# A change to a kernel

A Trainium2 kernel in Tile. Each change is traced through the code before it is run; then its result is given, and at the end why.

## The inputs

From the reference program:

~~~python
D_MODEL = 1024
BATCH = 1
SEQ = 256
DEPTH = 2
D_FF = 2816
HEAD_DIM = 64
N_Q_HEADS = 16
N_KV_HEADS = 2
Q_PER_KV = N_Q_HEADS // N_KV_HEADS
ATTN_WIDTH = N_Q_HEADS * HEAD_DIM
KV_WIDTH = N_KV_HEADS * HEAD_DIM
WINDOW = 128
ATTN_BLOCK = 128
SGU_CHUNK = 128
SGU_GROUPS = 8
SGU_GROUP_CH = 128
SGU_WIDTH = SGU_GROUPS * SGU_GROUP_CH
IN_SPLIT_SIZES = (ATTN_WIDTH, KV_WIDTH, KV_WIDTH, SGU_WIDTH, SGU_WIDTH, D_MODEL, D_MODEL)
IN_WIDTH = sum(IN_SPLIT_SIZES)
IN_SPLIT_POINTS = tuple(int(p) for p in np.cumsum(IN_SPLIT_SIZES)[:-1])
RMS_EPS = 1e-6
LN_EPS = 1e-5
MASK_VALUE = -1e30
kernel_name = "hybrid_swa_sink_gmlp_macaron_sandwich"
_drawn_inputs = setup_inputs
def setup_inputs(seed: int = 0) -> dict:
    key = jax.random.key(seed)
    ks = iter(jax.random.split(key, 32))
    f32 = jnp.float32
    def nrm(shape, fan_in, scale=1.0):
        return jax.random.normal(next(ks), shape, f32) * (scale * fan_in ** -0.5)
    def gain(shape):
        return 1.0 + 0.05 * jax.random.normal(next(ks), shape, f32)
    L, D = DEPTH, D_MODEL
    return {
        "x": jax.random.normal(next(ks), (BATCH, SEQ, D), f32),
        "ffn1_pre_g": gain((L, D)),
        "ffn1_w1": nrm((L, D, 2 * D_FF), D),
        "ffn1_w2": nrm((L, D_FF, D), D_FF),
        "ffn1_post_g": gain((L, D)),
        "mix_pre_g": gain((L, D)),
        "w_in": nrm((L, D, IN_WIDTH), D),
        "attn_sinks": 0.5 * jax.random.normal(next(ks), (L, N_Q_HEADS), f32),
        "sgu_ln_g": gain((L, SGU_WIDTH)),
        "sgu_ln_b": 0.02 * jax.random.normal(next(ks), (L, SGU_WIDTH), f32),
        "sgu_w": nrm((L, SGU_GROUPS, SGU_CHUNK, SGU_CHUNK), SGU_CHUNK, 0.5),
        "sgu_b": gain((L, SGU_GROUPS, SGU_CHUNK)),
        "w_attn_branch": nrm((L, ATTN_WIDTH, D), ATTN_WIDTH),
        "w_sgu_branch": nrm((L, SGU_WIDTH, D), SGU_WIDTH),
        "w_out": nrm((L, D, D), D),
        "mix_post_g": gain((L, D)),
        "ffn2_pre_g": gain((L, D)),
        "ffn2_w1": nrm((L, D, 2 * D_FF), D),
        "ffn2_w2": nrm((L, D_FF, D), D_FF),
        "ffn2_post_g": gain((L, D)),
    }
def setup_inputs(seed=0):
    import zlib
    import numpy as np
    out = dict(_drawn_inputs(seed))
    spreads = {}
    factors = {'attn_sinks': 4.665, 'sgu_ln_g': 3.855, 'sgu_ln_b': 8.0}
    for name, (base, spread) in spreads.items():
        noise = np.random.default_rng([zlib.crc32(name.encode()), seed]).standard_normal(out[name].shape)
        drawn = base * np.exp(spread * noise) if base else spread * noise
        out[name] = __import__('jax').numpy.asarray(drawn.astype(out[name].dtype))
    for name, factor in factors.items():
        out[name] = (out[name] * factor).astype(out[name].dtype)
    return out
~~~

## The kernel

This version passes the check below. Parts that the changes do not touch are left out, as marked.

~~~python
from contextlib import ExitStack
import concourse.bass as bass
import concourse.tile as tile
from concourse import mybir
from concourse._compat import with_exitstack
from concourse.masks import make_identity
F32 = mybir.dt.float32
F32R = mybir.dt.float32r
I32 = mybir.dt.int32
AF = mybir.ActivationFunctionType
ALU = mybir.AluOpType
PSUM = bass.MemoryType.PSUM
P = 128
D = 1024
KD = D // P
S = 256
NT = S // P
F = 2816
FC = F // P
FA = 4
DEPTH = 2
NH = 16
NKV = 2
HD = 64
G = 8
RMS_EPS = 1e-6
LN_EPS = 1e-5
MASK = -1e30
RING = 9
RAW = 4
STAG = 4
AHEAD = 7
HOLD = 4
LEAD = (9, 7, 5, 2)
LEAD_MIX = (6, 5, 4, 2)
AMONG = {1: "m8", 3: "n8"}
TURN = 1
TURN1 = 1
CUT = 128
WARM = (11, 8)
ATTEND = (14, 17, 20, 24, 27, 29)
GATING = (8, 10, 8, 11)
@with_exitstack
def trunk(ctx: ExitStack, tc: tile.TileContext, a: dict, out: bass.AP):
    nc = tc.nc
    def pool(name, bufs, **kw):
        return ctx.enter_context(tc.tile_pool(name=name, bufs=bufs, **kw))
    const = pool("const", 1)
    rawp = pool("raw", RAW)
    ring = pool("ring", RING)
    xtp = pool("xt", 1)
    m8 = pool("m8", 6)
    n8 = pool("n8", 2)
    t4 = pool("t4", 2)
    t2 = pool("t2", 6)
    kvp = pool("kv", 1)
    gp = pool("gp", 2)
# ... lines 58 to 63 left out
    def new(p, shape, tag, dt=F32, **kw):
        ids[0] += 1
        return p.tile(shape, dt, tag=tag, name=f"{tag}_{ids[0]}", **kw)
    def f(ap):
        return ap.bitcast(F32)
    def flat(ap):
        return ap.rearrange("p a b -> p (a b)")
    class Stream:
        def __init__(self):
            self.src, self.where = [], []
            self.raw, self.split = {}, {}
            self.loaded = self.ready = 0
            self.free = RING
        def add(self, src, where="ring"):
            self.src.append(src)
            self.where.append(where)
            return len(self.src) - 1
        def load(self, n):
            while self.loaded < min(n, len(self.src)):
                u = self.loaded
                self.raw[u] = new(rawp, [P, 1024], "raw")
                nc.sync.dma_start(self.raw[u], self.src[u])
                self.loaded += 1
        def upto(self, n, spare=0):
            while self.ready < min(n, len(self.src)):
                u = self.ready
                if self.where[u] == "ring":
                    if self.free <= spare:
                        return
                    self.free -= 1
                self.load(u + 1)
                if self.where[u] == "ring":
                    h, lo = new(ring, [P, 1024], "wh", F32R), new(ring, [P, 1024], "wl", F32R)
                else:
                    at = self.where[u]
                    both = new({"m8": m8, "n8": n8}[at], [P, 2, 1024], at, F32R)
                    h, lo = both[:, 0, :], both[:, 1, :]
                raw = self.raw.pop(u)
                nc.scalar.copy(h, raw)
                nc.vector.tensor_tensor(out=lo, in0=raw, in1=f(h), op=ALU.subtract)
                self.split[u] = (h, lo)
                self.ready += 1
                self.load(u + 1 + RAW)
        def __getitem__(self, u):
            self.upto(u + 1)
            return self.split[u]
        def done(self, u):
            self.free += self.where[u] == "ring"
    st = Stream()
    def split(h, lo, src):
        nc.scalar.copy(h, src)
        nc.vector.tensor_tensor(out=lo, in0=src, in1=f(h), op=ALU.subtract)
    def halves():
        return [slice(h * 512, (h + 1) * 512) for h in range(2)]
    def square(parts, h, src):
        junk = new(t2, [P, 512], "t2")
        nc.scalar.activation(junk, src, AF.Square, accum_out=parts[:, h:h + 1])
    def rsqrt(sums):
        ys, ws = [], []
        for v, k in sums:
            y = new(tiny, [P, 1], "ry")
            nc.vector.tensor_scalar(out=y.bitcast(I32), in0=v.bitcast(I32), scalar1=-0.5,
                                    scalar2=float(0x5F3759DF + (k << 23)), op0=ALU.mult, op1=ALU.add)
            ys.append(y)
        for v, k in sums:
            w = new(tiny, [P, 1], "rw")
            nc.vector.tensor_scalar(out=w, in0=v, scalar1=-0.5 / 4.0 ** k, scalar2=None, op0=ALU.mult)
            ws.append(w)
        for _ in range(3):
            ts = []
            for y, w in zip(ys, ws):
                t = new(tiny, [P, 1], "rt")
                nc.vector.scalar_tensor_tensor(out=t, in0=y, scalar=w, in1=y, op0=ALU.mult, op1=ALU.mult)
                ts.append(t)
            for i, t in enumerate(ts):
                y = new(tiny, [P, 1], "ry")
                nc.vector.scalar_tensor_tensor(out=y, in0=t, scalar=1.5, in1=ys[i], op0=ALU.add, op1=ALU.mult)
                ys[i] = y
        return ys
    def total(parts):
        v = new(tiny, [P, 1], "rv")
        nc.vector.scalar_tensor_tensor(out=v, in0=parts[:, 0:1], scalar=D * RMS_EPS, in1=parts[:, 1:2],
                                       op0=ALU.add, op1=ALU.add)
        return v
    def bank():
        return new(mm, [P, 512], "mm")
    def transpose4(src, c0):
        ps = bank().rearrange("p (a b) -> p a b", a=4)
        for k in range(4):
            nc.tensor.transpose(ps[:, k, :], src[:, (c0 + k) * P:(c0 + k + 1) * P], ident)
        return ps
    def rows_of(t):
        return slice(t * P, (t + 1) * P)
    def gain(name, l):
        g = new(gp, [P, D], "gain")
        nc.sync.dma_start(g, a[name][l:l + 1, :].partition_broadcast(P))
        return g
    def diagonal(rs):
        n = len(rs)
        dg = new(t2, [P, n, P], "t2")
        for i, r in enumerate(rs):
            nc.vector.tensor_scalar(out=dg[:, i, :], in0=ident, scalar1=r, scalar2=None, op0=ALU.mult)
        return dg
    def spread(dg):
        n = dg.shape[1]
        ps = bank()[:, 0:n * P]
        nc.tensor.matmul(ps, ones, flat(dg), start=True, stop=True)
        rb = new(t2, [P, n, P], "t2")
        nc.scalar.copy(flat(rb), ps)
        return rb
    def bc4(ap):
        return ap.unsqueeze(1).to_broadcast([P, 4, P])
    def passes(o, sh, sl, wh, wl, which, start, stop):
        every = ((sh, wh), (sh, wl), (sl, wh))
        for i in which:
            nc.tensor.matmul(o, every[i][0], every[i][1], start=start and i == 0, stop=stop and i == 2)
    def feature_major(o, u, ah, al):
        wh, wl = st[u]
        for k in range(KD):
            ks = slice(k * P, (k + 1) * P)
            nc.tensor.matmul(o, wh[:, ks], ah[:, k, :], start=(k == 0), stop=False)
            nc.tensor.matmul(o, wh[:, ks], al[:, k, :], start=False, stop=False)
            nc.tensor.matmul(o, wl[:, ks], ah[:, k, :], start=False, stop=(k == KD - 1))
        st.done(u)
    def feature_pair(o, u, both):
        wh, wl = st[u]
        wide = [(o, wh, flat(both[:, k]), k) for k in range(KD)]
        narrow = [(o[:, 0:S], wl, both[:, k, 0, :], k) for k in range(KD)]
        todo = wide[:-1] + narrow + wide[-1:]
        for i, (out_, w, x, k) in enumerate(todo):
            nc.tensor.matmul(out_, w[:, k * P:(k + 1) * P], x, start=(i == 0), stop=(i == len(todo) - 1))
        st.done(u)
    class FirstFFN:
        def __init__(self, l, i, early=()):
            self.units = list(early)
            for u in range(len(early), 8):
                self.units.append(st.add(a[f"ffn{i}_w1"][l, u], "m8" if u < HOLD else "ring"))
            self.o = [None, None]
        def begin(self, t):
            self.o[t] = [bank(), bank()]
        def steps(self, t, xth, xtl):
            def one(half, k, which=(0, 1, 2)):
                h, lo = st[self.units[half * 4 + k // 2]]
                ws = slice(k % 2 * 512, (k % 2 + 1) * 512)
                passes(self.o[t][half], xth[:, k, rows_of(t)], xtl[:, k, rows_of(t)], h[:, ws], lo[:, ws],
                       which, k == 0, k == KD - 1)
                if t == 1 and k % 2 and 2 in which:
                    st.done(self.units[half * 4 + k // 2])
            hi = [lambda k=k: one(0, k, (0, 1)) for k in range(4)]
            lo = [lambda k=k: one(0, k, (2,)) for k in range(4)]
            rest = [lambda h=h, k=k: one(h, k, (0, 1, 2)) for h in range(2) for k in range(4 * (1 - h), KD)]
            return hi, lo, rest, one
# ... lines 216 to 226 left out
            def turn():
                split(hts[0][0][:, 0:FA, rows_of(t)], hts[0][1][:, 0:FA, rows_of(t)], transpose4(hh, 0))
            return turn
    class FirstMix:
        def __init__(self, l):
            self.units = [st.add(a["w_in"][l, u], "m8" if u < HOLD else "ring") for u in range(10)]
            self.o = [None, None]
            self.kv = [None, None]
        def begin(self, t):
            self.o[t] = [bank(), bank()]
        def steps(self, t, xth, xtl):
            def one(k, which):
                h, lo = st[self.units[k]]
                for i in which:
                    for o, b in zip(self.o[t], halves()):
                        passes(o, xth[:, k, rows_of(t)], xtl[:, k, rows_of(t)], h[:, b], lo[:, b],
                               (i,), k == 0, k == KD - 1)
                if t == 1 and 2 in which:
                    st.done(self.units[k])
            def two(k):
                if k == 0:
                    self.kv[t] = bank()
                h, lo = st[self.units[8 + k // 4]]
                ws = slice(k % 4 * 256, (k % 4 + 1) * 256)
                passes(self.kv[t][:, 0:256], xth[:, k, rows_of(t)], xtl[:, k, rows_of(t)], h[:, ws], lo[:, ws],
                       (0, 1, 2), k == 0, k == KD - 1)
                if t == 1 and k % 4 == 3:
                    st.done(self.units[8 + k // 4])
            hi = [lambda k=k: one(k, (0, 1)) for k in range(4)]
            lo = [lambda k=k: one(k, (2,)) for k in range(4)]
            rest = [lambda k=k: one(k, (0, 1, 2)) for k in range(4, KD)] + [lambda k=k: two(k) for k in range(KD)]
            return hi, lo, rest
        late = 6
        def finish(self, t, r, kv):
            vs, vv, kth, ktl, lng, lnb = kv
            sc = 1.0 if r is None else r
            o2 = self.kv[t]
            kd = new(t2, [P, NKV, 2, HD], "t2")
            ksrc = o2[:, P:2 * P].rearrange("p (g d) -> p g d", g=NKV)
            for i in range(2):
                nc.vector.tensor_scalar(out=kd[:, :, i, :], in0=ksrc, scalar1=sc, scalar2=None, op0=ALU.mult)
            for o, b in zip(self.o[t], halves()):
                nc.scalar.activation(vs[:, t, b], o, AF.Gelu, scale=sc)
            vsrc = o2[:, 0:P].rearrange("p (g d) -> p g d", g=NKV)
            nc.scalar.activation(vv[:, t, :, 0, :], vsrc, AF.Copy, scale=sc)
            nc.vector.scalar_tensor_tensor(out=vv[:, t, :, 1, :], in0=vsrc, scalar=sc,
                                           in1=f(vv[:, t, :, 0, :]), op0=ALU.mult, op1=ALU.subtract)
            def turn():
                kp = bank()[:, 0:NKV * P].rearrange("p (a b) -> p a b", a=NKV)
                for g in range(NKV):
                    nc.tensor.transpose(kp[:, g, :], kd[:, g, :, :].rearrange("p r d -> p (r d)"), ident)
                nc.scalar.copy(kth[:, :, rows_of(t)], kp)
                for r in range(2):
                    b = slice(r * HD, (r + 1) * HD)
                    nc.vector.tensor_tensor(out=ktl[r][b, :, rows_of(t)], in0=kp[b], in1=f(kth[b, :, rows_of(t)]),
                                            op=ALU.subtract)
                sums = new(tiny2, [P, 2, 6], "st")
                for h in range(2):
                    nc.vector.bn_stats(sums[:, h, :], vs[:, t, h * 512:(h + 1) * 512])
                mv = new(tiny2, [P, 2], "mv")
                nc.vector.bn_aggr(mv, sums.rearrange("p a b -> p (a b)"))
                ve = new(tiny, [P, 1], "rv")
                nc.vector.tensor_scalar(out=ve, in0=mv[:, 1:2], scalar1=LN_EPS, scalar2=None, op0=ALU.add)
                rs, = rsqrt([(ve, 0)])
                nc.vector.tensor_scalar(out=vs[:, t, :], in0=vs[:, t, :], scalar1=mv[:, 0:1], scalar2=rs,
                                        op0=ALU.subtract, op1=ALU.mult)
                nc.gpsimd.tensor_tensor(out=vs[:, t, :], in0=vs[:, t, :], in1=lng, op=ALU.mult)
                nc.gpsimd.tensor_tensor(out=vs[:, t, :], in0=vs[:, t, :], in1=lnb, op=ALU.add)
            return turn
    def project(units, lhs, k_post, gpost, gpre, nxt, xt):
        n = len(units)
        n0 = n - STAG
        o = [[bank(), bank()] for _ in range(NT)]
        def one(t, c, h, b):
            lh, ll = lhs(c)
            wh, wl = st[units[c]]
            passes(o[t][h], lh[:, rows_of(t)], ll[:, rows_of(t)], wh[:, b], wl[:, b], (0, 1, 2), c == 0, c == n - 1)
        end = units[-1] + 1
        fence = end if nxt is None else nxt.first.units[-1] + 1
        lead = LEAD if n > KD else LEAD_MIX
        for c in range(n0):
            for t in range(NT):
                for h, b in enumerate(halves()):
                    one(t, c, h, b)
            st.done(units[c])
            left = n0 - 1 - c
            st.upto(min(end + lead[left], fence) if left < len(lead) else min(units[c] + AHEAD + 1, end))
        parts = [new(tiny2, [P, 2], "parts") for _ in range(NT)]
        og = [new(t4, [P, D], "t4") for _ in range(NT)]
        def measure(t, h):
            square(parts[t], h, o[t][h])
        def weigh_o(t, h):
            b = halves()[h]
            nc.vector.tensor_tensor(out=og[t][:, b], in0=o[t][h], in1=gpost[:, b], op=ALU.mult)
        def add(t, h, r):
            b = halves()[h]
            nc.vector.scalar_tensor_tensor(out=xs[t][:, b], in0=og[t][:, b], scalar=r, in1=xs[t][:, b],
                                           op0=ALU.mult, op1=ALU.add)
        def weigh_x(t, h):
            b = halves()[h]
            nc.vector.tensor_tensor(out=og[t][:, b], in0=xs[t][:, b], in1=gpre[:, b], op=ALU.mult)
        def scale(t, r):
            for b in halves():
                nc.vector.tensor_scalar(out=og[t][:, b], in0=og[t][:, b], scalar1=r, scalar2=None, op0=ALU.mult)
        def head(t, between=None):
            for h in range(2):
                for c in range(n0, n):
                    if h == 1 and c == n - TURN and between:
                        between()
                    one(t, c, h, halves()[h])
                    if t == h == 1:
                        st.done(units[c])
                measure(t, h)
                if h == 0:
                    weigh_o(t, 0)
        if nxt is None:
            root = new(tiny, [P, 1], "rb")
            nc.scalar.activation(root, ones[:, 0:1], AF.Sqrt)
            head(0)
            c = new(t2, [P, 512], "t2")
            nc.scalar.copy(c, o[0][1])
            nc.gpsimd.tensor_tensor(out=og[0][:, 512:D], in0=c, in1=gpost[:, 512:D], op=ALU.mult)
# ... lines 349 to 384 left out
        xth, xtl = xt
        first = nxt.first
        def turn(t, h):
            return transpose4(og[t], h * 4)
        def quarter(t, h):
            return og[t].rearrange("p (a b) -> p a b", a=KD)[:, h * 4:h * 4 + 4, :]
        def high(t, h, ps):
            nc.scalar.copy(xth[:, h * 4:h * 4 + 4, rows_of(t)], ps)
        def low(t, h, ps):
            at = (slice(None), slice(h * 4, h * 4 + 4), rows_of(t))
            nc.vector.tensor_tensor(out=xtl[at], in0=ps, in1=f(xth[at]), op=ALU.subtract)
# ... lines 396 to 403 left out
        def turn00():
            ps[0] = turn(0, 0)
            high(0, 0, ps[0])
# ... lines 407 to 409 left out
        hi, lo, rest = first.steps(0, xth, xtl)[:3]
# ... lines 411 to 446 left out
        hi, lo, rest = first.steps(1, xth, xtl)[:3]
# ... lines 448 to 460 left out
    class FFN:
        def __init__(self, l, i, early=()):
            self.l, self.i = l, i
            w1, w2 = a[f"ffn{i}_w1"][l], a[f"ffn{i}_w2"][l]
            self.first = FirstFFN(l, i, early)
            n = 2 * (FC - FA)
            self.cols = [st.add(w1[8 + u]) for u in range(n)]
            self.rows = [st.add(w2[u]) for u in range(FC)]
            self.into = None
            self.pre, self.post, self.k_post = f"ffn{i}_pre_g", f"ffn{i}_post_g", 4
        def prepare(self):
            self.into = [(new(m8, [P, 8, S], "m8", F32R), new(m8, [P, 8, S], "m8", F32R))]
        def lhs(self, c):
            return self.into[c // 8][0][:, c % 8, :], self.into[c // 8][1][:, c % 8, :]
        def middle(self, xt, xth, xtl, turn1, early):
            for _ in range(2):
                self.into.append((new(m8, [P, 8, S], "m8", F32R), new(m8, [P, 8, S], "m8", F32R)))
            for c in range(FA, FC):
                o = [bank(), bank()]
                us = self.cols[(c - FA) * 2:(c - FA) * 2 + 2]
                for half in range(2):
                    feature_pair(o[half], us[half], xt)
                if c == FA + 2:
                    turn1()
                s = new(t2, [P, 512], "t2")
                y = s.rearrange("p (a b) -> p a b", a=2)
                for half in range(2):
                    nc.scalar.copy(y[:, half, :], o[half][:, S:2 * S])
                    nc.vector.tensor_tensor(out=y[:, half, :], in0=o[half][:, 0:S], in1=y[:, half, :], op=ALU.add)
                    if half == 0:
                        nc.scalar.activation(y[:, 0, :], y[:, 0, :], AF.Silu)
                nc.vector.tensor_tensor(out=y[:, 1, :], in0=y[:, 0, :], in1=y[:, 1, :], op=ALU.mult)
                st.upto(us[1] + 1 + AHEAD)
                hh, hl = self.lhs(c)
                split(hh, hl, s[:, S:2 * S])
                if c == FA + 2:
                    early()
    class Mix:
        def __init__(self, l):
# ... lines 500 to 503 left out
            self.q = [st.add(w[10 + j]) for j in range(KD)]
            self.gb = [st.add(w[34 + j]) for j in range(KD)]
            self.sg = [st.add(a["w_sgu_branch"][l, j]) for j in range(KD)]
            self.ga = [st.add(w[26 + j]) for j in range(KD)]
            self.at = [st.add(a["w_attn_branch"][l, j]) for j in range(KD)]
            self.rows, self.among = [], []
            for j in range(KD):
                self.rows.append(st.add(a["w_out"][l, j]))
                if j in AMONG:
                    self.among.append(st.add(a["ffn2_w1"][l, len(self.among)], AMONG[j]))
            self.into = None
            self.pre, self.post, self.k_post = "mix_pre_g", "mix_post_g", 5
        def tables(self):
            l = self.l
            self.wt = new(lay, [P, G, P], "wt")
            nc.sync.dma_start(self.wt, a["sgu_w"][:, l])
            nc.gpsimd.affine_select(out=self.wt, in_=self.wt, compare_op=ALU.is_ge, fill=0.0, base=0,
                                    pattern=[[0, G], [1, P]], channel_multiplier=-1)
            self.sb = new(lay, [P, G, P], "sb")
            nc.sync.dma_start(self.sb, a["sgu_b"][l:l + 1].partition_broadcast(P))
        def prepare(self):
            vs = new(n8, [P, NT, D], "n8")
            vv = new(kvp, [P, NT, NKV, 2, HD], "vv", F32R)
            kth = new(kvp, [P, NKV, S], "kth", F32R)
            self.into = (vs, vv, kth, ktl, gain("sgu_ln_g", self.l), gain("sgu_ln_b", self.l))
        def lhs(self, c):
            return self.mh[:, c, :], self.ml[:, c, :]
        def gating(self, g):
            vs = self.into[0]
            ps = bank().rearrange("p (a b c) -> p a b c", a=2, b=NT)
            for i in range(2):
                for n in range(NT):
                    nc.tensor.matmul(ps[:, i, n, :], vs[:, n, (g + i) * P:(g + i + 1) * P], self.wt[:, g + i, :],
                                     start=True, stop=True)
            y = new(t2, [P, 2, NT, P], "t2")
            nc.vector.tensor_tensor(out=y, in0=ps, in1=self.sb[:, g:g + 2, :].unsqueeze(2).to_broadcast([P, 2, NT, P]),
                                    op=ALU.add)
            yf = y.rearrange("p a n t -> p a (n t)")
            nc.vector.tensor_tensor(out=yf, in0=yf, in1=self.ut[:, g:g + 2, :], op=ALU.mult)
            split(self.ysh[:, g:g + 2, :], self.ysl[:, g:g + 2, :], yf)
        def attend(self, g, n, heads):
            _, vv, kth, ktl = self.into[:4]
            l, qs_, yah, yal = self.l, self.qs, self.yah, self.yal
            nh = len(heads)
            order = heads[0::2] + heads[1::2]
            nk = (n + 1) * P
            qs = rows_of(n)
            half = nh // 2
            s = [bank().rearrange("p (a b) -> p a b", a=half) for _ in range(2)]
            for i in range(half):
                for r in range(2):
                    q_ = qs_[r][:, heads[0] // 2 + i, qs]
                    nc.tensor.matmul(s[r][:, i, :], q_, kth[:, g, 0:nk], start=True, stop=False)
                    nc.tensor.matmul(s[r][:, i, :], q_, ktl[r][:, g, 0:nk], start=False, stop=True)
            yield 2
            m = new(tiny2, [P, 8], "m")
            p = new(t4, [P, nh, nk], "t4")
            mk = mask.rearrange("p a b -> p (a b)")[:, 256 - nk:]
            for i, hd in enumerate(order):
                nc.vector.tensor_tensor_reduce(out=p[:, i, :], in0=s[i // half][:, i % half, :], in1=mk, scale=1.0,
                                               scalar=sinks[:, l, hd:hd + 1], op0=ALU.add, op1=ALU.max,
                                               accum_out=m[:, i:i + 1])
            nm = new(tiny2, [P, 8], "nm")
            nc.vector.tensor_scalar(out=nm[:, :nh], in0=m[:, :nh], scalar1=-1.0, scalar2=None, op0=ALU.mult)
            sk = new(tiny2, [P, 8], "sk")
            nc.vector.tensor_tensor(
                out=sk[:, :nh].rearrange("p (r j) -> p r j", r=2),
                in0=sinks[:, l, heads[0]:heads[0] + nh].rearrange("p (j r) -> p r j", r=2),
                in1=nm[:, :nh].rearrange("p (r j) -> p r j", r=2), op=ALU.add)
            sm = new(tiny2, [P, 8], "sm")
            for i in range(nh):
                nc.scalar.activation(p[:, i, :], p[:, i, :], AF.Exp, bias=nm[:, i:i + 1],
                                     accum_out=sm[:, i:i + 1])
            nc.scalar.activation(sk[:, :nh], sk[:, :nh], AF.Exp)
            yield 2
            dn = new(tiny2, [P, 8], "dn")
            nc.vector.tensor_tensor(out=dn[:, :nh], in0=sm[:, :nh], in1=sk[:, :nh], op=ALU.add)
            rd = new(tiny2, [P, 8], "rd")
            nc.vector.reciprocal(rd[:, :nh], dn[:, :nh])
            nc.gpsimd.tensor_tensor(out=p, in0=p, in1=rd[:, :nh].unsqueeze(2).to_broadcast([P, nh, nk]),
                                    op=ALU.mult)
            yield 3
            parts = []
            for i0 in range(0, half, 2):
                four = (i0, i0 + 1, half + i0, half + i0 + 1)
                for c in range(n + 1):
                    ps = bank()
                    for i, hd in enumerate(four):
                        nc.tensor.transpose(ps[:, i * P:(i + 1) * P], p[:, hd, c * P:(c + 1) * P], ident)
                    ph, pl = new(t2, [P, 512], "t2", F32R), new(t2, [P, 512], "t2", F32R)
                    split(ph, pl, ps)
                    parts.append((i0, c, ph, pl))
            yield 2
            outs = []
            for i0, c, ph, pl in parts:
                if c == 0:
                    o = bank()
                    outs.append((i0, o))
                v = vv[:, c, g].rearrange("p r d -> p (r d)")
                nc.tensor.matmul(o, v, ph, start=(c == 0), stop=False)
                nc.tensor.matmul(o, v, pl, start=False, stop=(c == n))
            yield 1
            for i0, o in outs:
                o = o.rearrange("p (a b) -> p a b", a=4)
                y0, y = new(t2, [P, 2, P], "t2"), new(t2, [P, 2, P], "t2")
                parity = [(slice(r * HD, (r + 1) * HD), slice((1 - r) * HD, (2 - r) * HD), slice(2 * r, 2 * r + 2))
                          for r in range(2)]
                for own, other, rs in parity:
                    nc.scalar.copy(y0[own], o[other, rs, :])
                for own, other, rs in parity:
                    nc.vector.tensor_tensor(out=y[own], in0=o[own, rs, :], in1=y0[own], op=ALU.add)
                js = slice(heads[0] // 2 + i0, heads[0] // 2 + i0 + 2)
                split(yah[:, js, qs], yal[:, js, qs], y)
        def middle(self, xt, xth, xtl, turn1, early):
            todo = {}
            now = [0]
            def at(slot, fn):
                todo.setdefault(slot, []).append(fn)
            def pairs(units, ah, al, evac):
                for j in range(KD):
                    for fn in todo.pop((now[0], 0), ()):
                        fn()
                    if j % 2 == 0:
                        o = bank().rearrange("p (a b) -> p a b", a=2)
                    feature_major(o[:, j % 2, :], units[j], ah, al)
                    for fn in todo.pop((now[0], 1), ()):
                        fn()
                    if units is self.at:
                        st.upto(self.rows[-1] + 1, 1)
                    else:
                        st.upto(units[j] + 1 + AHEAD)
                    if j % 2:
                        at((now[0] + 1, 1), lambda j=j, o=o: evac(j - 1, o))
                    now[0] += 1
            def drain():
                for k in sorted(todo):
                    for fn in todo.pop(k):
                        fn()
            self.ut = new(n8, [P, G, S], "n8")
            at((4, 0), turn1)
            at((5, 1), early)
            self.ysh, self.ysl = new(m8, [P, G, S], "m8", F32R), new(m8, [P, G, S], "m8", F32R)
            for i, slot in enumerate(GATING):
                at((slot, 0), lambda i=i: self.gating(2 * i))
            pairs(self.u, xth, xtl, lambda j, o: nc.scalar.activation(self.ut[:, j:j + 2, :], o, AF.Gelu))
            self.qs = new(m8, [P, KD, S], "m8", F32R), new(m8, [P, KD, S], "m8", F32R)
            self.yah, self.yal = new(m8, [P, KD, S], "m8", F32R), new(m8, [P, KD, S], "m8", F32R)
            def evac_q(j, o):
                js = slice(j, j + 2)
                own = [(self.qs[r], slice(r * HD, (r + 1) * HD), slice((1 - r) * HD, (2 - r) * HD)) for r in range(2)]
                for q, b, _ in own:
                    nc.scalar.mul(q[b, js, :], o[b], 0.125)
                for q, b, other in own:
                    nc.vector.scalar_tensor_tensor(out=q[other, js, :], in0=o[b], scalar=0.125,
                                                   in1=f(q[b, js, :]), op0=ALU.mult, op1=ALU.subtract)
            calls = []
            for g in range(NKV):
                h0 = g * 8
                calls.append((g, 0, list(range(h0, h0 + 8))))
                for i0 in range(0, 8, 4):
                    calls.append((g, 1, list(range(h0 + i0, h0 + i0 + 4))))
            def go(gen):
                wait = next(gen, None)
                if wait is not None:
                    at((now[0] + wait, 0), lambda: go(gen))
            for slot, call in zip(ATTEND, calls):
                at((slot, 0), lambda call=call: go(self.attend(*call)))
            pairs(self.q, xth, xtl, evac_q)
            gb = new(n8, [P, KD, S], "n8")
            pairs(self.gb, xth, xtl, lambda j, o: nc.scalar.copy(gb[:, j:j + 2, :], o))
            so = new(n8, [P, KD, S], "n8")
            pairs(self.sg, self.ysh, self.ysl, lambda j, o: nc.scalar.copy(so[:, j:j + 2, :], o))
            ga = new(m8, [P, KD, S], "m8")
            pairs(self.ga, xth, xtl, lambda j, o: nc.scalar.copy(ga[:, j:j + 2, :], o))
            def gates():
                for gt in (gb, ga):
                    for h in range(2):
                        hs = slice(h * 4, h * 4 + 4)
                        nc.scalar.activation(gt[:, hs, :], gt[:, hs, :], AF.Sigmoid)
                        if gt is gb:
                            nc.gpsimd.tensor_tensor(out=so[:, hs, :], in0=so[:, hs, :], in1=gb[:, hs, :],
                                                    op=ALU.mult)
            at((now[0], 1), gates)
            self.mh, self.ml = new(m8, [P, KD, S], "m8", F32R), new(m8, [P, KD, S], "m8", F32R)
            def merge(j, o):
                js = slice(j, j + 2)
                y = new(t2, [P, 2, S], "t2")
                nc.vector.tensor_tensor(out=y, in0=o, in1=ga[:, js, :], op=ALU.mult)
                nc.gpsimd.tensor_tensor(out=y, in0=y, in1=so[:, js, :], op=ALU.add)
                split(self.mh[:, js, :], self.ml[:, js, :], y)
            pairs(self.at, self.yah, self.yal, merge)
            drain()
    subs = []
    for l in range(DEPTH):
        subs += [FFN(l, 1), Mix(l)]
        subs.append(FFN(l, 2, subs[-1].among))
    ident = new(const, [P, P], "ident")
    make_identity(nc, ident)
# ... lines 702 to 711 left out
    ones = new(const, [P, P], "ones")
    nc.gpsimd.memset(ones, 1.0)
    mask = new(const, [P, 2, P], "mask")
    nc.gpsimd.memset(mask, 0.0)
    nc.gpsimd.affine_select(out=mask[:, 0, :], in_=mask[:, 0, :], compare_op=ALU.is_gt, fill=MASK,
                            base=0, pattern=[[1, P]], channel_multiplier=-1)
    nc.gpsimd.affine_select(out=mask[:, 1, :], in_=mask[:, 1, :], compare_op=ALU.is_ge, fill=MASK,
                            base=0, pattern=[[-1, P]], channel_multiplier=1)
    ktl = [new(const, [P, NKV, S], f"ktl{r}", F32R) for r in range(2)]
    for k in ktl:
        nc.gpsimd.memset(f(k), 0.0)
    first = subs[0].first
    xu = new(n8, [P, KD, S], "n8", F32R), new(n8, [P, KD, S], "n8", F32R)
    xg = [new(t4, [P, KD, P], "t4") for _ in range(NT)]
    def quarter0(t, h):
        return slice(None), slice(h * 4, h * 4 + 4), rows_of(t)
    def weigh(t, h, ps):
        ks = slice(h * 4, h * 4 + 4)
        nc.vector.tensor_tensor(out=xg[t][:, ks, :], in0=ps, in1=g0[:, ks].unsqueeze(2).to_broadcast([P, 4, P]),
                                op=ALU.mult)
    def high0(x, t, h):
        nc.scalar.copy(x[0][quarter0(t, h)], xg[t][:, h * 4:h * 4 + 4, :])
    def low0(x, t, h):
        nc.vector.tensor_tensor(out=x[1][quarter0(t, h)], in0=xg[t][:, h * 4:h * 4 + 4, :],
                                in1=f(x[0][quarter0(t, h)]), op=ALU.subtract)
    one = []
    for t in range(NT):
        first.begin(t)
        one.append(first.steps(t, *xu)[3])
    def units(u, tiles=range(NT)):
        for t in tiles:
            for k in range(2):
                one[t](u // 4, u % 4 * 2 + k)
    def part(u, t, which):
        for k in range(2):
            one[t](u // 4, u % 4 * 2 + k, which)
    def warm(n):
        for _ in range(n):
            nc.tensor.transpose(cold[:, 0:P], ident, ident)
# ... lines 751 to 789 left out
    st.upto(6)
    units(3)
    st.upto(8)
    units(4)
    rb = spread(dg)
    both = new(xtp, [P, KD, 2, S], "xt", F32R)
    xt = both[:, :, 0, :], both[:, :, 1, :]
    for t in range(NT):
        for h in range(2):
            ks = slice(h * 4, h * 4 + 4)
            nc.vector.tensor_tensor(out=xg[t][:, ks, :], in0=xg[t][:, ks, :], in1=bc4(rb[:, t, :]), op=ALU.mult)
            high0(xt, t, h)
            low0(xt, t, h)
        st.upto(9 + t)
        units(5 + t)
    units(7)
    st.upto(8 + AHEAD)
    subs[0].prepare()
    turns = [first.finish(t, r01[t], subs[0].into) for t in range(NT)]
    def turn1():
        for turn in turns:
            turn()
    for i, sub in enumerate(subs):
        last = i == len(subs) - 1
        nxt = None if last else subs[i + 1]
        gains = []
        def early():
            gains.append(gain(sub.post, i // 3))
            if not last:
                gains.append(gain(nxt.pre, (i + 1) // 3))
            if i == 0:
                nc.sync.dma_start(sinks, a["attn_sinks"].unsqueeze(0).partition_broadcast(P))
            if isinstance(nxt, Mix):
                nxt.tables()
        sub.middle(both, *xt, turn1, early)
        turn1 = project(sub.rows, sub.lhs, sub.k_post, gains[0], None if last else gains[1], nxt, xt)
def kernel(**inputs):
    import numpy as np
    import concourse.bacc as bacc
    from concourse.bass_utils import run_bass_kernel_spmd
    L = DEPTH
    src = {k: np.asarray(v) for k, v in inputs.items()}
    def cols(w):
        n = w.shape[2] // P
        return w.reshape(L, KD, P, n, P).transpose(0, 3, 2, 1, 4).reshape(L, n, P, KD * P)
    def rows(w, k):
        n = w.shape[2]
        m = w.shape[1] // P // k
        return w.reshape(L, m, k, P, n).transpose(0, 1, 3, 2, 4).reshape(L, m, P, k * n)
    arrays = {"x": src["x"].reshape(S, D)}
    for i in (1, 2):
        w1 = src[f"ffn{i}_w1"]
        g, u = w1[:, :, :F], w1[:, :, F:]
        na = FA * P
        b = np.stack([cols(g[:, :, na:]), cols(u[:, :, na:])], axis=2)
        arrays[f"ffn{i}_w1"] = np.concatenate(
            [rows(g[:, :, :na], 2), rows(u[:, :, :na], 2), b.reshape(L, -1, P, KD * P)], axis=1)
        arrays[f"ffn{i}_w2"] = src[f"ffn{i}_w2"].reshape(L, FC, P, D)
        for s in ("pre_g", "post_g"):
            arrays[f"ffn{i}_{s}"] = src[f"ffn{i}_{s}"]
    q, k, v, u, vs, ga, gb = np.split(src["w_in"], np.cumsum([1024, 128, 128, 1024, 1024, 1024]), axis=2)
    arrays["w_in"] = np.concatenate(
        [rows(vs, 1), rows(np.concatenate([v, k], axis=2), 4), cols(q), cols(u), cols(ga), cols(gb)], axis=1)
    arrays["w_attn_branch"] = cols(src["w_attn_branch"])
    arrays["w_sgu_branch"] = cols(src["w_sgu_branch"])
    arrays["w_out"] = rows(src["w_out"], 1)
    arrays["mix_pre_g"], arrays["mix_post_g"] = src["mix_pre_g"], src["mix_post_g"]
    arrays["attn_sinks"] = src["attn_sinks"]
    for s in ("sgu_ln_g", "sgu_ln_b"):
        arrays[s] = src[s]
    arrays["gain0"] = src["ffn1_pre_g"][0].reshape(KD, P).T
    arrays["sgu_w"] = src["sgu_w"].transpose(3, 0, 1, 2)
    arrays["sgu_b"] = src["sgu_b"]
    arrays = {f"in_{n}": np.ascontiguousarray(x) for n, x in arrays.items()}
    nc = bacc.Bacc("TRN2", target_bir_lowering=False, num_devices=1, dynamic_dma_scratch_size=256)
    args = {n[3:]: nc.dram_tensor(n, x.shape, F32, kind="ExternalInput").ap() for n, x in arrays.items()}
    out = nc.dram_tensor("out", (S, D), F32, kind="ExternalOutput").ap()
    with tile.TileContext(nc) as tc:
        trunk(tc, args, out)
    r = run_bass_kernel_spmd(nc, [arrays], core_ids=[0])
    return r.results[0]["out"].reshape(1, S, D)
~~~

## The check

Each version is built for the chip and then run in the instruction-level simulator with its race detector on. The run must end, and the outputs must be finite and agree with the reference within bounds. A version can fail by a data race, a semaphore race, a deadlock, NaN or inf, wrong values, a read of memory that it has not written, or a refusal by the build. The simulator fills memory that was never written with NaN and refuses most reads of bytes that still belong to an earlier tile. Tile gives a tile its slot at its first write; tiles of one tag take their slots in the order in which the code first writes them, while other ready work may be reordered; a deadlock over slots is found when the kernel is built.

## Change 1, to the kernel above

~~~diff
--- before.py
+++ after.py
@@ -32,14 +32,14 @@
 AHEAD = 7
 HOLD = 4
 LEAD = (9, 7, 5, 2)
-LEAD_MIX = (6, 5, 4, 2)
+LEAD_MIX = (6, 5, 4, 3)
 AMONG = {1: "m8", 3: "n8"}
 TURN = 1
 TURN1 = 1
 CUT = 128
 WARM = (11, 8)
-ATTEND = (14, 17, 20, 24, 27, 29)
-GATING = (8, 10, 8, 11)
+ATTEND = (13, 16, 19, 22, 25, 28)
+GATING = (9, 10, 11, 12)
 @with_exitstack
 def trunk(ctx: ExitStack, tc: tile.TileContext, a: dict, out: bass.AP):
     nc = tc.nc
@@ -74,6 +74,7 @@
             self.raw, self.split = {}, {}
             self.loaded = self.ready = 0
             self.free = RING
+            self.rest = None
         def add(self, src, where="ring"):
             self.src.append(src)
             self.where.append(where)
@@ -98,14 +99,22 @@
                     at = self.where[u]
                     both = new({"m8": m8, "n8": n8}[at], [P, 2, 1024], at, F32R)
                     h, lo = both[:, 0, :], both[:, 1, :]
-                raw = self.raw.pop(u)
-                nc.scalar.copy(h, raw)
-                nc.vector.tensor_tensor(out=lo, in0=raw, in1=f(h), op=ALU.subtract)
+                nc.scalar.copy(h, self.raw[u])
                 self.split[u] = (h, lo)
                 self.ready += 1
+                self.low()
+                self.rest = u
+        def low(self):
+            if self.rest is not None:
+                u = self.rest
+                self.rest = None
+                h, lo = self.split[u]
+                nc.vector.tensor_tensor(out=lo, in0=self.raw.pop(u), in1=f(h), op=ALU.subtract)
                 self.load(u + 1 + RAW)
         def __getitem__(self, u):
             self.upto(u + 1)
+            if self.rest == u:
+                self.low()
             return self.split[u]
         def done(self, u):
             self.free += self.where[u] == "ring"
@@ -288,12 +297,12 @@
                 ve = new(tiny, [P, 1], "rv")
                 nc.vector.tensor_scalar(out=ve, in0=mv[:, 1:2], scalar1=LN_EPS, scalar2=None, op0=ALU.add)
                 rs, = rsqrt([(ve, 0)])
-                nc.vector.tensor_scalar(out=vs[:, t, :], in0=vs[:, t, :], scalar1=mv[:, 0:1], scalar2=rs,
-                                        op0=ALU.subtract, op1=ALU.mult)
-                nc.gpsimd.tensor_tensor(out=vs[:, t, :], in0=vs[:, t, :], in1=lng, op=ALU.mult)
-                nc.gpsimd.tensor_tensor(out=vs[:, t, :], in0=vs[:, t, :], in1=lnb, op=ALU.add)
+                nc.vector.scalar_tensor_tensor(out=vs[:, t, :], in0=vs[:, t, :], scalar=mv[:, 0:1], in1=lng,
+                                               op0=ALU.subtract, op1=ALU.mult)
+                nc.vector.scalar_tensor_tensor(out=vs[:, t, :], in0=vs[:, t, :], scalar=rs, in1=lnb,
+                                               op0=ALU.mult, op1=ALU.add)
             return turn
-    def project(units, lhs, k_post, gpost, gpre, nxt, xt):
+    def project(units, lhs, k_post, gpost, gpre, nxt, xt, behind=None):
         n = len(units)
         n0 = n - STAG
         o = [[bank(), bank()] for _ in range(NT)]
@@ -305,10 +314,14 @@
         fence = end if nxt is None else nxt.first.units[-1] + 1
         lead = LEAD if n > KD else LEAD_MIX
         for c in range(n0):
+            if behind:
+                behind(c, 0)
             for t in range(NT):
                 for h, b in enumerate(halves()):
                     one(t, c, h, b)
             st.done(units[c])
+            if behind:
+                behind(c, 1)
             left = n0 - 1 - c
             st.upto(min(end + lead[left], fence) if left < len(lead) else min(units[c] + AHEAD + 1, end))
         parts = [new(tiny2, [P, 2], "parts") for _ in range(NT)]
@@ -535,12 +548,17 @@
                 for n in range(NT):
                     nc.tensor.matmul(ps[:, i, n, :], vs[:, n, (g + i) * P:(g + i + 1) * P], self.wt[:, g + i, :],
                                      start=True, stop=True)
+            yield 1
             y = new(t2, [P, 2, NT, P], "t2")
             nc.vector.tensor_tensor(out=y, in0=ps, in1=self.sb[:, g:g + 2, :].unsqueeze(2).to_broadcast([P, 2, NT, P]),
                                     op=ALU.add)
             yf = y.rearrange("p a n t -> p a (n t)")
             nc.vector.tensor_tensor(out=yf, in0=yf, in1=self.ut[:, g:g + 2, :], op=ALU.mult)
-            split(self.ysh[:, g:g + 2, :], self.ysl[:, g:g + 2, :], yf)
+            yield 1
+            nc.scalar.copy(self.ysh[:, g:g + 2, :], yf)
+            yield 1
+            nc.vector.tensor_tensor(out=self.ysl[:, g:g + 2, :], in0=yf, in1=f(self.ysh[:, g:g + 2, :]),
+                                    op=ALU.subtract)
         def attend(self, g, n, heads):
             _, vv, kth, ktl = self.into[:4]
             l, qs_, yah, yal = self.l, self.qs, self.yah, self.yal
@@ -555,7 +573,7 @@
                     q_ = qs_[r][:, heads[0] // 2 + i, qs]
                     nc.tensor.matmul(s[r][:, i, :], q_, kth[:, g, 0:nk], start=True, stop=False)
                     nc.tensor.matmul(s[r][:, i, :], q_, ktl[r][:, g, 0:nk], start=False, stop=True)
-            yield 2
+            yield 3
             m = new(tiny2, [P, 8], "m")
             p = new(t4, [P, nh, nk], "t4")
             mk = mask.rearrange("p a b -> p (a b)")[:, 256 - nk:]
@@ -570,19 +588,20 @@
                 out=sk[:, :nh].rearrange("p (r j) -> p r j", r=2),
                 in0=sinks[:, l, heads[0]:heads[0] + nh].rearrange("p (j r) -> p r j", r=2),
                 in1=nm[:, :nh].rearrange("p (r j) -> p r j", r=2), op=ALU.add)
+            yield 1
             sm = new(tiny2, [P, 8], "sm")
             for i in range(nh):
                 nc.scalar.activation(p[:, i, :], p[:, i, :], AF.Exp, bias=nm[:, i:i + 1],
                                      accum_out=sm[:, i:i + 1])
             nc.scalar.activation(sk[:, :nh], sk[:, :nh], AF.Exp)
-            yield 2
+            yield 3
             dn = new(tiny2, [P, 8], "dn")
             nc.vector.tensor_tensor(out=dn[:, :nh], in0=sm[:, :nh], in1=sk[:, :nh], op=ALU.add)
             rd = new(tiny2, [P, 8], "rd")
             nc.vector.reciprocal(rd[:, :nh], dn[:, :nh])
             nc.gpsimd.tensor_tensor(out=p, in0=p, in1=rd[:, :nh].unsqueeze(2).to_broadcast([P, nh, nk]),
                                     op=ALU.mult)
-            yield 3
+            yield 4
             parts = []
             for i0 in range(0, half, 2):
                 four = (i0, i0 + 1, half + i0, half + i0 + 1)
@@ -593,32 +612,38 @@
                     ph, pl = new(t2, [P, 512], "t2", F32R), new(t2, [P, 512], "t2", F32R)
                     split(ph, pl, ps)
                     parts.append((i0, c, ph, pl))
-            yield 2
+            yield 5
             outs = []
             for i0, c, ph, pl in parts:
                 if c == 0:
                     o = bank()
-                    outs.append((i0, o))
+                    outs.append((i0, o.rearrange("p (a b) -> p a b", a=4)))
                 v = vv[:, c, g].rearrange("p r d -> p (r d)")
                 nc.tensor.matmul(o, v, ph, start=(c == 0), stop=False)
                 nc.tensor.matmul(o, v, pl, start=False, stop=(c == n))
+            yield 2
+            y0, y = [new(t2, [P, half, P], "t2") for _ in range(2)]
+            sides = [(slice(r * HD, (r + 1) * HD), slice((1 - r) * HD, (2 - r) * HD), slice(2 * r, 2 * r + 2),
+                      slice(i0, i0 + 2), o) for i0, o in outs for r in range(2)]
+            for own, other, rs, js, o in sides:
+                nc.scalar.copy(y0[own, js], o[other, rs, :])
             yield 1
-            for i0, o in outs:
-                o = o.rearrange("p (a b) -> p a b", a=4)
-                y0, y = new(t2, [P, 2, P], "t2"), new(t2, [P, 2, P], "t2")
-                parity = [(slice(r * HD, (r + 1) * HD), slice((1 - r) * HD, (2 - r) * HD), slice(2 * r, 2 * r + 2))
-                          for r in range(2)]
-                for own, other, rs in parity:
-                    nc.scalar.copy(y0[own], o[other, rs, :])
-                for own, other, rs in parity:
-                    nc.vector.tensor_tensor(out=y[own], in0=o[own, rs, :], in1=y0[own], op=ALU.add)
-                js = slice(heads[0] // 2 + i0, heads[0] // 2 + i0 + 2)
-                split(yah[:, js, qs], yal[:, js, qs], y)
+            for own, other, rs, js, o in sides:
+                nc.vector.tensor_tensor(out=y[own, js], in0=o[own, rs, :], in1=y0[own, js], op=ALU.add)
+            yield 1
+            js = slice(heads[0] // 2, heads[0] // 2 + half)
+            nc.scalar.copy(yah[:, js, qs], y)
+            yield 1
+            nc.vector.tensor_tensor(out=yal[:, js, qs], in0=y, in1=f(yah[:, js, qs]), op=ALU.subtract)
         def middle(self, xt, xth, xtl, turn1, early):
             todo = {}
             now = [0]
             def at(slot, fn):
                 todo.setdefault(slot, []).append(fn)
+            def go(gen, half):
+                wait = next(gen, None)
+                if wait is not None:
+                    at(divmod(half + wait, 2), lambda: go(gen, half + wait))
             def pairs(units, ah, al, evac):
                 for j in range(KD):
                     for fn in todo.pop((now[0], 0), ()):
@@ -633,19 +658,19 @@
                     else:
                         st.upto(units[j] + 1 + AHEAD)
                     if j % 2:
-                        at((now[0] + 1, 1), lambda j=j, o=o: evac(j - 1, o))
+                        half = 2 * now[0] + 3
+                        at(divmod(half, 2), lambda j=j, o=o, half=half: go(evac(j - 1, o), half))
                     now[0] += 1
-            def drain():
-                for k in sorted(todo):
-                    for fn in todo.pop(k):
-                        fn()
             self.ut = new(n8, [P, G, S], "n8")
             at((4, 0), turn1)
             at((5, 1), early)
             self.ysh, self.ysl = new(m8, [P, G, S], "m8", F32R), new(m8, [P, G, S], "m8", F32R)
             for i, slot in enumerate(GATING):
-                at((slot, 0), lambda i=i: self.gating(2 * i))
-            pairs(self.u, xth, xtl, lambda j, o: nc.scalar.activation(self.ut[:, j:j + 2, :], o, AF.Gelu))
+                at((slot, 0), lambda i=i, slot=slot: go(self.gating(2 * i), 2 * slot))
+            def to(dst, j, o, func=AF.Copy):
+                nc.scalar.activation(dst[:, j:j + 2, :], o, func)
+                yield from ()
+            pairs(self.u, xth, xtl, lambda j, o: to(self.ut, j, o, AF.Gelu))
             self.qs = new(m8, [P, KD, S], "m8", F32R), new(m8, [P, KD, S], "m8", F32R)
             self.yah, self.yal = new(m8, [P, KD, S], "m8", F32R), new(m8, [P, KD, S], "m8", F32R)
             def evac_q(j, o):
@@ -653,6 +678,7 @@
                 own = [(self.qs[r], slice(r * HD, (r + 1) * HD), slice((1 - r) * HD, (2 - r) * HD)) for r in range(2)]
                 for q, b, _ in own:
                     nc.scalar.mul(q[b, js, :], o[b], 0.125)
+                yield 1
                 for q, b, other in own:
                     nc.vector.scalar_tensor_tensor(out=q[other, js, :], in0=o[b], scalar=0.125,
                                                    in1=f(q[b, js, :]), op0=ALU.mult, op1=ALU.subtract)
@@ -662,19 +688,15 @@
                 calls.append((g, 0, list(range(h0, h0 + 8))))
                 for i0 in range(0, 8, 4):
                     calls.append((g, 1, list(range(h0 + i0, h0 + i0 + 4))))
-            def go(gen):
-                wait = next(gen, None)
-                if wait is not None:
-                    at((now[0] + wait, 0), lambda: go(gen))
             for slot, call in zip(ATTEND, calls):
-                at((slot, 0), lambda call=call: go(self.attend(*call)))
+                at((slot, 0), lambda slot=slot, call=call: go(self.attend(*call), 2 * slot))
             pairs(self.q, xth, xtl, evac_q)
             gb = new(n8, [P, KD, S], "n8")
-            pairs(self.gb, xth, xtl, lambda j, o: nc.scalar.copy(gb[:, j:j + 2, :], o))
+            pairs(self.gb, xth, xtl, lambda j, o: to(gb, j, o))
             so = new(n8, [P, KD, S], "n8")
-            pairs(self.sg, self.ysh, self.ysl, lambda j, o: nc.scalar.copy(so[:, j:j + 2, :], o))
+            pairs(self.sg, self.ysh, self.ysl, lambda j, o: to(so, j, o))
             ga = new(m8, [P, KD, S], "m8")
-            pairs(self.ga, xth, xtl, lambda j, o: nc.scalar.copy(ga[:, j:j + 2, :], o))
+            pairs(self.ga, xth, xtl, lambda j, o: to(ga, j, o))
             def gates():
                 for gt in (gb, ga):
                     for h in range(2):
@@ -690,9 +712,15 @@
                 y = new(t2, [P, 2, S], "t2")
                 nc.vector.tensor_tensor(out=y, in0=o, in1=ga[:, js, :], op=ALU.mult)
                 nc.gpsimd.tensor_tensor(out=y, in0=y, in1=so[:, js, :], op=ALU.add)
-                split(self.mh[:, js, :], self.ml[:, js, :], y)
+                yield 2
+                nc.scalar.copy(self.mh[:, js, :], y)
+                yield 1
+                nc.vector.tensor_tensor(out=self.ml[:, js, :], in0=y, in1=f(self.mh[:, js, :]), op=ALU.subtract)
             pairs(self.at, self.yah, self.yal, merge)
-            drain()
+            def behind(c, part):
+                for fn in todo.pop((now[0] + c, part), ()):
+                    fn()
+            return behind
     subs = []
     for l in range(DEPTH):
         subs += [FFN(l, 1), Mix(l)]
@@ -821,8 +849,8 @@
                 nc.sync.dma_start(sinks, a["attn_sinks"].unsqueeze(0).partition_broadcast(P))
             if isinstance(nxt, Mix):
                 nxt.tables()
-        sub.middle(both, *xt, turn1, early)
-        turn1 = project(sub.rows, sub.lhs, sub.k_post, gains[0], None if last else gains[1], nxt, xt)
+        behind = sub.middle(both, *xt, turn1, early)
+        turn1 = project(sub.rows, sub.lhs, sub.k_post, gains[0], None if last else gains[1], nxt, xt, behind)
 def kernel(**inputs):
     import numpy as np
     import concourse.bacc as bacc
~~~

### Trace

1. Hunks in diff order.
   - Constants: `LEAD_MIX` last entry 2 to 3; new `ATTEND` and `GATING` slots.
   - `Stream`: the `lo` subtract of a unit moves into `low()`; tags raw, wh, wl, m8, n8.
   - `finish`: three ops over `vs` become two `scalar_tensor_tensor`.
   - `project`: gains `behind`, called twice per trip.
   - `gating`: becomes a generator; tags mm and t2, tiles `ysh`, `ysl`.
   - `attend`: new yields; `y0`, `y` become one `[P, half, P]` pair per call.
   - `middle`: a half-slot scheduler `go(gen, half)`; all evacuations become generators; `evac_q` and `merge` yield; `drain` becomes `behind`.
   - Last hunk: passes `behind` from `middle` to `project`.

2. Stream. Does any unit get used without its `lo`? For unit u, `upto` emits `nc.scalar.copy(h, self.raw[u])`, then `self.low()` for u-1, then sets `self.rest = u`. `st[u]` runs `if self.rest == u: self.low()`, so a read through `st[u]` always follows the subtract. Raw slots: `low` of u-1 calls `load(u - 1 + 1 + RAW)`, so raws u to u+3 are held, which is 4 of 4, and raw u-1 has had its last read emitted just before. The early return on `self.free <= spare` leaves `rest` pending, and the same `__getitem__` line picks it up.

3. `LEAD_MIX`. With n = 8 and n0 = 4, trip c = 0 has left = 3 and calls `st.upto(min(end + 3, fence))`. Units end and end+1 are the m8 ones (u = 2, 3 of the next FFN); end+2 is a ring unit. Rows 1 to 7 hold 7 of 9 ring slots after `st.done(units[0])`, so a slot is free. The m8 tiles before it are `yah`, `yal`, `ga`, `mh`, `ml` and one among unit: 6 of 6. `yah` and `yal` have had their last reads emitted in slot 47, so the two new m8 units find slots.

4. `finish`. The value is (v - mean) * lng, then times rs plus lnb, the same LayerNorm algebra. The [P, 1] scalars and both SBUF tensor inputs start at partition 0, so the quadrant hazard that the Trainium skill's Vector engine page describes does not arise.

5. Gating. Slots 9, 10, 11, 12 start at halves 18, 20, 22, 24. The `ut` evacuations of u pairs fall at (2,1), (4,1), (6,1), (8,1), half 17 at the latest; the multiply by `ut` for slot 9 is at half 19. `ysl` of the last group is emitted at half 27, and the `sg` phase that reads it starts at slot 24. This is in order.

6. Merge and `behind`. The `at` phase covers slots 40 to 47. The last pair has now = 47, half = 97, so (48,1): `behind(0, 1)`. `mh` follows at 99, (49,1), and `ml` at 100, (50,0), which is `behind(2, 0)`. Columns 6 and 7 are read only from `head`, after c = 3. The pair 4, 5 ends at 96, (48,0), before trip 0's matmuls. `gates` at (40,1) is appended after the `ga` evacuation of half 81, which has the same key, and the list keeps that order.

7. Slot counts in attend, with starts at halves 26, 32, 38, 44, 50, 56. From a start h: reduce at h+3, exp at h+4, reciprocal at h+7, transposes at h+11, products at h+16, `y0` at h+18, `y` at h+19, `yah` at h+20, `yal` at h+21.
   - `t4`: `p` lives h+3 to h+11; the next starts at h+9 and the third at h+15, so 2 of 2.
   - `t2`: four `ph`/`pl` tiles over h+11 to h+16 plus the previous call's `y0`, `y` over h+12 to h+15, so 6 of 6. The gating `y` tiles end by half 27 and merge starts at 85, so neither adds to it.
   - Banks in program order: two pair banks, two score banks, two output banks and two short-lived transpose banks at most. The mm pool's `bufs` is in the left-out lines.

8. Are the queries complete when call 0 reads them? Call 0 is `(0, 0, [0..7])`, nh = 8, half = 4, and its matmuls read `qs_[r][:, heads[0] // 2 + i, qs]` for i = 0..3: all 128 partitions, column blocks 0 to 3. The q phase takes slots 8 to 15.
   - Blocks 0, 1: j = 1 at now = 9, half = 21. `nc.scalar.mul(q[b, js, :], ...)` at (10,1), then after `yield 1` the `q[other, js, :]` write at half 22, (11,0). Both precede slot 13.
   - Blocks 2, 3: j = 3 at now = 11, half = 2*11 + 3 = 25, so the `mul` runs at (12,1). The `yield 1` puts the `q[other, js, :]` write at half 26, `divmod(26, 2)` = (13, 0).

   `ATTEND[0]` = 13 puts call 0 at (13, 0) too. So the two share one key, and the list order decides.

9. List order at (13, 0). `at` appends to the key's list. The loop `for slot, call in zip(ATTEND, calls)` runs before `pairs(self.q, ...)`, so the attend entry is first; the evacuation's second part is appended only when (12,1) executes. `for fn in todo.pop((now[0], 0), ())` then runs attend first. It emits the score matmuls, including i = 2 and i = 3, up to `yield 3`; only afterwards are `qs[0][64:128, 2:4]` and `qs[1][0:64, 2:4]` first written. Before the change, `evac_q` did both writes at (12,1) and call 0 came at slot 14.

10. What does the matmul find there? Tile derives dependencies from the traced order, so the later vector write becomes a write after the read, not a producer for it. The `qs` tiles own their m8 slots already, because the `mul`s of halves 21 and 25 wrote other parts. The six m8 slots had held FFN weight units and `into` tiles, so the unwritten parts hold bytes of earlier tiles. The read is ordered, so it is no race, and no wait cycle follows from it.

11. Remaining attend calls. Call 1 at half 32 reads blocks 0 and 1, complete by half 22. Call 3 at half 44 reads blocks 4 to 7, the last completed at half 34, (17,0). Only call 0 is early, in both layers.

12. Weighing. The Stream, gating, merge and slot-count suspicions close on printed lines; the bank total rests on an unseen `bufs`. The fault of steps 8 to 10 follows from the traced order and does not depend on timing. The forecast is that the simulator refuses the score matmul of the first attend call in layer 0, as a read of `qs` bytes that this tile has not written and that still belong to an earlier tile.

Verdict before the run: it reads memory that it has not written, or goes out of bounds (chance of passing: 4 in 100).

### Result

The version read memory that it had not written, or went out of bounds.

~~~text
RuntimeError: Attempt to read data for sbuf tensor m8_496_2559 (id: 432) accessed memory that's potentially conflicting with
  - m8_104_453 (line 66, id: 99)
~~~

## Trying a fix

Steps 8 to 10 found this: m8_496 (id 432), the tensor read, is likely one of the `qs` pair, and m8_104 (id 99) an earlier holder of its slot. Call 0 must follow half 26; moving all six starts one slot keeps their six-half spacing and `t2` counts.

~~~diff
--- before.py
+++ after.py
@@ -39,5 +39,5 @@
 CUT = 128
 WARM = (11, 8)
-ATTEND = (13, 16, 19, 22, 25, 28)
+ATTEND = (14, 17, 20, 23, 26, 29)
 GATING = (9, 10, 11, 12)
 @with_exitstack
~~~

Call 0 now starts at half 28, after both `qs` writes of blocks 2 and 3 at halves 25 and 26. Starts stay six halves apart, so the `t2` and `t4` counts among calls hold. The last call writes `yal` at half 79, before slot 40 reads it and before merge at 85. The unseen `bufs` of the mm pool, and any second fault hidden by the first, remain the risk; a pass is likely. Chance of passing: 86 in 100.

The patched version passed the check.

The pass bears out that call 0 came too early: its score matmuls now follow half 26. The patch cures the order, not just the message. It gives up part of the earlier starts: calls 0, 1, 2 and 5 are back at 14, 17, 20 and 29 as before the change, while calls 3 and 4 keep 23 and 26 in place of 24 and 27. Calls 1 to 5 move a slot though their reads were in order, and call 0 by two halves where one would clear the write. Another place, not run, is `evac_q`: with `yield from ()` in place of its `yield 1` both writes fall at (12, 1). Deleting the yield alone would leave `evac_q` no generator, and `go` calls `next` on it. The patched version was not run on a chip.

## Why change 1 failed

Entries of one key run in the order in which `at` appended them, a rule that comes from the code: `todo.setdefault(slot, []).append(fn)`, then `for fn in todo.pop((now[0], 0), ())`. Before the change, both writes in one `evac_q` call and a start one slot later kept the read behind them.

A chip would be harmed (not run): Tile orders accesses by the traced code, so the matmul takes stale bytes as query terms and gives wrong scores.

The trace in hindsight. Steps 8 to 10 decided it and hold against the code: the two keys, the append order, then the read of unwritten bytes. Step 7's bank total rested on the left-out `bufs` of the mm pool, and said so. The failure came from a read in the simulator, so the build, which finds a deadlock over slots, had found none over banks or `t2`. The patched version, with the same six-half spacing one slot later, passed the whole check, so no second fault showed there; a fault that only the earlier starts would bring is not ruled out.

To carry over. When an evacuation is cut by a yield into a keyed schedule, recompute the key of its last write and compare it with the first reader's key; at equal keys, check which entry was appended first.
